# A change to a kernel

A Trainium2 kernel in raw Bass. Each change is traced through the code before it is run; then its result is given, and at the end why.

## The inputs

From the reference program:

~~~python
D_MODEL = 1024
BATCH = 1
SEQ = 512
DEPTH = 2
GRID_W = 64
CTX_LEN = 256
N_MIXERS = 4
HEAD_DIM = 64
ATTN_SCALE = HEAD_DIM ** -0.5
ROPE_THETA = 10000.0
NORM_EPS = 1e-6
Q_BLOCK = 128
N_MOD = 6
DA_HEADS = D_MODEL // (2 * HEAD_DIM)
NA_HEADS = D_MODEL // HEAD_DIM
NA_ROWS_MAX = 8
NA_COLS = 16
LRU_WIDTH = D_MODEL
LRU_BLOCK = 256
LRU_BLOCKS = LRU_WIDTH // LRU_BLOCK
LRU_CONV = 4
LRU_C = 8.0
GQA_Q_HEADS = D_MODEL // HEAD_DIM
GQA_KV_HEADS = GQA_Q_HEADS // 4
D_FF = 4 * D_MODEL
N_META = 16
BLOCK = 128
WINDOW = 128
RET_HEADS = 8
RET_QK_DIM = D_MODEL // 16
RET_V_DIM = D_MODEL // 8
ATT_Q_HEADS = 8
ATT_KV_HEADS = 2
ATT_GROUP = ATT_Q_HEADS // ATT_KV_HEADS
ATT_HEAD_DIM = D_MODEL // 16
ROPE_DIM = ATT_HEAD_DIM // 4
ROPE_THETA_2 = 500000.0
XPOS_THETA = 10000.0
D_FF_2 = 4 * D_MODEL
EPS = 1e-6
NEG_INF = -1e30
RET_QK = RET_HEADS * RET_QK_DIM
RET_V = RET_HEADS * RET_V_DIM
ATT_Q = ATT_Q_HEADS * ATT_HEAD_DIM
ATT_KV = ATT_KV_HEADS * ATT_HEAD_DIM
def setup_inputs(seed=0):
    out = dict(first_inputs(seed))
    for name, value in second_inputs(seed + 1).items():
        if name != "x":
            out[name + "_2"] = value
    return out
def setup_inputs(seed=0):
    import zlib
    import numpy as np
    out = dict(_drawn_inputs(seed))
    spreads = {}
    factors = {'norm1_g': 7.991,
     'a_q_norm_g': 8.0,
     'a_k_norm_g': 8.0,
     'a_lambda_q1': 4.96,
     'a_lambda_k1': 7.683,
     'a_lambda_q2': 4.882,
     'a_lambda_k2': 6.884,
     'a_subln_g': 3.7,
     'b_q_norm_g': 8.0,
     'b_k_norm_g': 8.0,
     'b_rpb': 23.563,
     'norm_mix_post_2': 7.536,
     'norm_ff_pre_2': 2.99,
     'norm_ff_post_2': 9.009,
     'attn_sink_2': 8.0}
    for name, (base, spread) in spreads.items():
        noise = np.random.default_rng([zlib.crc32(name.encode()), seed]).standard_normal(out[name].shape)
        drawn = base * np.exp(spread * noise) if base else spread * noise
        out[name] = jnp.asarray(drawn.astype(out[name].dtype))
    for name, factor in factors.items():
        out[name] = (out[name] * factor).astype(out[name].dtype)
    return out
~~~

## The kernel

This version passes the check below. Parts that the changes do not touch are left out, as marked.

~~~python
import itertools
from contextlib import ExitStack
import numpy as np
import concourse.bass as bass
from concourse import mybir
F32 = mybir.dt.float32
F32R = mybir.dt.float32r
ALU = mybir.AluOpType
ACT = mybir.ActivationFunctionType
AX = mybir.AxisListType.X
P = 128
D = 1024
KT = D // P
N_LAT, N_CTX, N_META = 512, 256, 16
N_ALL = N_LAT + N_CTX
N_HYB = N_META + N_LAT
HD = 64
SCALE = HD ** -0.5
# ... lines 19 to 22 left out
REL_W = N_LAT + N_HYB
# ... lines 24 to 33 left out
class Tokens:
    def __init__(self, *spans):
        self.spans, self.n, self.tiles = spans, spans[-1][1], []
        for s, (lo, hi) in enumerate(spans):
            odd = (hi - lo) % P
            for a, n in ([(lo, odd)] if odd else []) + [(a, P) for a in range(lo + odd, hi, P)]:
                self.tiles.append((s, a, n))
    def rows(self, span):
# ... lines 42 to 47 stand in the diff
    def wait_ge(self, sem, value):
        return self
    def matmul(self, *a, **k):
        return self
    transpose = activation = tensor_tensor = tensor_scalar = scalar_tensor_tensor = matmul
    tensor_reduce = tensor_copy = reciprocal = memset = bn_stats = bn_aggr = dma_start = matmul
class Signals:
# ... lines 55 to 58 left out
    def tick(self, sem, *events, by=1):
        if sem not in self.sems:
            self.sems[sem] = self.new("s_" + sem)
        self.count[sem] = self.count.get(sem, 0) + by
        here = (self.sems[sem], self.count[sem])
        self.newest[sem.split("_")[0]] = here
        for event in events:
            self.place[event] = here
        return self.sems[sem], by
    def at(self, *event):
        return self.place.get(event, (None, 0))
# ... lines 70 to 75 left out
    def wait_ge(self, sem, value):
        if value > self.passed.get(id(sem), 0):
            self.passed[id(sem)] = value
            self.engine.wait_ge(sem, value)
# ... lines 80 to 117 left out
    for _ in pieces:
# ... lines 119 to 173 left out
    for _ in range(tiles):
# ... lines 175 to 177 left out
def program(nc, t):
    stack = ExitStack()
    with stack:
# ... lines 181 to 202 left out
        SCR = sb("scratch", [P, 6, N_ALL], F32, o_scr)
# ... lines 204 to 208 left out
        SHARED = con("shape_constants", t["con_shared"].shape[1])
        VEC = con("vectors", N_VEC)
        ident, perm_axial = SHARED[:, 0:128], SHARED[:, 128:256]
        outside = [SHARED[:, 256 + 32 * i:288 + 32 * i] for i in range(3)]
        ones, pair_ones, quarters = SHARED[:, 352:353], SHARED[:, 353:355], SHARED[:, 355:357]
# ... lines 214 to 223 left out
        RI = con("row_inverse_rms", 6)
# ... lines 225 to 227 left out
        HI_ = con("head_inverse_rms", 2 * 48)
# ... lines 229 to 237 left out
        HYB = N_HYB * 4
# ... lines 239 to 244 left out
        HID = [sb(f"hidden_{n}", [P, KT, N_ALL], F32R, o_r + i * HB) for i, n in enumerate(("hi", "lo"))]
# ... lines 246 to 263 left out
        OA = sb("window_out_T", [P, 4, N_HYB], F32, o_r + KT * HYB)
        RQ = sb("ret_q", [P, 2, N_HYB], F32, o_z)
        RK = sb("ret_k", [P, 2, N_HYB], F32, o_z + 2 * HYB)
        RV = [sb(f"ret_v{i}", [P, 5, 256], F32, o_z + 4 * HYB + i * 5120) for i in range(2)]
        DEC = [sb(f"decay{i}", [P, REL_W], F32, o_z + 4 * HYB + 10240 + i * REL_W * 4) for i in range(3)]
        SD = sb("ret_scores", [P, 2, 5, 272], F32, o_scr)
        DEC.append(sb("decay3", [P, REL_W], F32, o_scr + 10 * 272 * 4))
        RSQ = sb("ret_squares", [P, 2, 272], F32, o_scr + 10 * 272 * 4 + REL_W * 4)
        AQ = sb("win_q", [P, 4, N_HYB], F32, o_z)
        AK = sb("win_k", [P, N_HYB], F32, o_z + 4 * HYB)
        AV = sb("win_v", [P, 5, P], F32, o_z + 6 * HYB)
# ... lines 275 to 278 left out
        TMP = sb("hybrid_tmp", [P, 4, N_HYB], F32, o_lcl)
# ... lines 280 to 286 left out
        W_S = SCR[:, :, :].rearrange("p a b -> p (a b)")
        WS = [[W_S[:, 416 * (2 * i + s):416 * (2 * i + s) + 416] for s in range(2)] for i in range(2)]
        WWT = [W_S[:, 1664 + 512 * s:1664 + 512 * s + 512] for s in range(2)]
# ... lines 290 to 295 left out
        tick, at, note = signals.tick, signals.at, signals.note
# ... lines 297 to 301 left out
        ROW_TILES = [(N_META + P * i, P) for i in range(4)] + [(0, N_META)]
# ... lines 303 to 323 left out
        def geometry(qi):
            if qi == 4:
                return 0, N_META, [0], near_meta
            ts = [i for i in (qi - 1, qi, qi + 1) if 0 <= i < 4]
            a = P * (ts[0] - qi + 1)
            return N_META + P * qi, P, ts, near[:, a:a + P * len(ts)]
        def ret_var(g, span, part):
            c = 12 * ((2 * g + span) % 2) + 6 * part
            return RVAR[:, c:c + 6].rearrange("p (s t) -> p s t", s=2)
        def ret_before(layer, g, span):
            return (layer, g, 0) if span else (layer, g - 1, 1)
        def w_small(i, j, nq, n=1):
# ... lines 336 to 391 left out
        def tensor_program(e):
# ... lines 393 to 401 left out
            def take(*job):
                b = idle.pop(0)
                if holder[b] is not None:
                    e.wait_ge(*at("free", *holder[b]))
                holder[b] = job
                bank_of[job] = b
                return BANK[b]
# ... lines 409 to 463 left out
            def wide_weights(keys):
                pair = [weight(key) for key in keys]
# ... lines 466 to 468 left out
            def product_N(job, weights, xhi, xlo, tiles, ready, last):
                pair, h, l = weights
                view = take(*job)
                for t_, lo in enumerate(tiles):
                    to = 2 * P * t_
                    for k in range(KT):
                        if t_ == 0:
# ... lines 476 to 479 left out
                        for i, (a, b) in enumerate(((h, xhi), (h, xlo), (l, xhi))):
                            m = e.matmul(view[:, to:to + 2 * P], b[:, k, lo:lo + P], a[k // 4][:, k % 4, :],
                                         start=(k == 0 and i == 0), stop=(k == KT - 1 and i == 2))
                    if t_ == len(tiles) - 1:
# ... lines 484 to 488 left out
            def statistics(norm, span):
                e.wait_ge(*at("sum", norm, KT - 2, span))
                e.wait_ge(*at("sq", norm, KT - 1, span))
# ... lines 492 to 498 stand in the diff
            def broadcast(norm, span):
                a = norm_tokens(norm).spans[span][0]
# ... lines 501 to 507 stand in the diff
                return lambda k: [(part, norm, k, span) for part in ("hh", "hl") for span in range(2)]
# ... lines 509 to 539 left out
            def modulation(layer, m_from, m_to, by_pairs):
                def turn_rows(m0):
                    view = take("modc", layer, m0)
# ... lines 543 to 625 left out
            def project_heads(layer, g, w, ready):
# ... lines 627 to 629 left out
                def finish(hh, kind):
# ... lines 631 to 633 left out
                    if (hh, kind) == (0, 0):
                        stat.append(take("hs", layer, g))
                    for i, (_, lo, n) in enumerate(tok[kind].tiles):
# ... lines 637 to 639 left out
                    if layer == 0:
                        job = ("rot", layer, g, hh, kind)
                        view = take(*job)
# ... lines 643 to 664 left out
                for hh in range(2):
                    e.wait_ge(*at("hi48", layer, g))
                    for span, (a, _) in enumerate(ALL.spans):
                        job = ("ks", layer, g, hh, span)
                        view = take(*job)
# ... lines 670 to 678 stand in the diff
                note("pe", "projected", layer, g, "pe")
            def diff_units(g, fill, tail):
                b = g % 2
                def score(i):
                    hh, qt = DIFF[i]
                    e.wait_ge(*at("kd", 0, g, 1))
                    def scores(view, j, a, c):
                        r = slice(HD * j, HD * j + HD)
                        return e.matmul(view[:, 0:c - a], QK[b][r, hh, P * qt:P * qt + P], QK[b][r, 2 + hh, a:c],
                                        start=True, stop=True)
                    upper = take("s", 0, g, i, 0)
                    if qt < 4:
                        both = take("s", 0, g, i, 2)
                        scores(upper, 0, 0, N_LAT).then_inc(*tick("pe_scoreu", ("s", 0, g, i, 0)))
                        scores(both[:, 256:512], 1, N_LAT, N_ALL).then_inc(*tick("pe_scorel", ("half", 0, g, i)))
                        lower = take("s", 0, g, i, 1)
# ... lines 695 to 697 left out
                    else:
                        lower = take("s", 0, g, i, 1)
# ... lines 700 to 704 left out
                def turn_weights(i):
                    e.wait_ge(*at("w", 0, g, i))
                    for part, kts in enumerate((range(first_key(DIFF[i][1]) // P, 4), range(4, 6))):
                        if kts:
                            job = ("t", 0, g, i, part)
                            view = take(*job)
                            for k in kts:
                                m = e.transpose(view[:, P * (k - kts[0]):P * (k - kts[0]) + P],
                                                SCR[:, 2 + i % 2, P * k:P * k + P], ident)
                            m.then_inc(*tick("pe_turn", job))
# ... lines 715 to 725 left out
                def turn_out(i):
# ... lines 727 to 729 left out
                    e.transpose(view[:, 0:P], ON[i % 2], ident).then_inc(*tick("pe_value", ("ot", 0, g, i)))
# ... lines 731 to 734 left out
            def near_units(g, fill, tail):
                b = g % 2
                def score(i):
                    tt, qt = NEAR[i]
                    e.wait_ge(*at("kd", 1, g, 1))
                    views = [take("s", 1, g, i, s) for s in range(2)]
# ... lines 741 to 750 left out
                def turn_weights(i):
                    for s in range(2):
# ... lines 753 to 756 left out
                        m.then_inc(*tick("pe_turn", ("t", 1, g, i, s)))
# ... lines 758 to 820 left out
            def rotate(job, x, perm, copied, tok):
                e.wait_ge(*copied)
                e.wait_ge(*at("tables"))
                for span, (lo, hi) in enumerate(tok.spans):
                    view = take(*job, span)
# ... lines 826 to 828 left out
            def hybrid_layer(layer):
                w_in, tok, units = f"w_in{layer}", kept(layer), WINDOW[layer]
                ready = normed(("pre", layer))
                starts = [lo for lo, _ in ROW_TILES]
                def ret_project(g):
# ... lines 834 to 837 left out
                    for part in range(3):
                        yield from product_N(("rv", layer, g, part), weights, U_HI, U_LO,
                                             starts[2 * part:2 * part + 2], ready, part == 2)
                        if part == 0:
                            for kind, dst in ((0, RQ), (1, RK)):
# ... lines 843 to 850 left out
                def ret_scores(g, span):
# ... lines 852 to 854 left out
                        e.wait_ge(*at("rr", layer, g, kind))
                    for j, (k0, nk) in enumerate(ROW_TILES):
# ... lines 857 to 863 stand in the diff
                            close("rs", layer, g, span, j, s)
                def ret_values(g, span):
                    lo, hi = tok.spans[span]
                    e.wait_ge(*at("rvd", layer, g, 2))
                    for s in range(2):
# ... lines 869 to 877 stand in the diff
                    a = tok.spans[span][0]
                    view = take("rst", layer, g, span)
                    for s in range(2):
# ... lines 881 to 887 stand in the diff
                    a = tok.spans[span][0]
                    e.wait_ge(*at("rvp", layer, g, span))
                    for s in range(2):
                        job = ("rb", layer, g, span, s)
# ... lines 892 to 898 stand in the diff
                def ret_units(g, fill):
                    ret_scores(g, 0)
# ... lines 901 to 928 left out
                def win_project(*tiles):
                    for i in tiles:
                        x, of = (AQ[:, i, :], tok) if i < 4 else (AK, HYBRID)
# ... lines 932 to 936 left out
                run(product_T(("wv", layer), (w_in, 29), U_HI, U_LO, HYBRID, ready))
                e.wait_ge(*at("wvx", layer))
# ... lines 939 to 946 stand in the diff
                            *(gate_retention(m_) for m_ in range(4, KT)))
                def score(i):
# ... lines 949 to 955 stand in the diff
                    e.wait_ge(*at("wr", layer, 4))
# ... lines 957 to 977 stand in the diff
                    view = take("o", 2, layer, i)
# ... lines 979 to 989 stand in the diff
                for stage in sweep(len(units), (score, nothing, turn_weights, values, nothing, nothing), fill):
                    stage()
# ... lines 992 to 1027 left out
        def scalar_program(e):
# ... lines 1029 to 1035 left out
            def split_up_to(i):
                while split_to[0] <= i and split_to[0] < len(order):
                    n = split_to[0]
                    split_to[0] += 1
                    if order[n][1]:
# ... lines 1041 to 1045 left out
                        e.activation(whi[s % N_SPLIT][:, 0:kt, :], raw[n % N_RAW][:, 0:kt, :], ACT.Copy).then_inc(
# ... lines 1047 to 1061 left out
            def square(norm, k, span, x, *done):
# ... lines 1063 to 1066 left out
                if k == 0:
                    for s in over:
                        e.wait_ge(*at("stat", before, s))
                    to = SCR[:, 5, lo:hi]
                else:
# ... lines 1072 to 1075 left out
                    to = SCR[:, square_row(norm, k), lo:hi]
                e.activation(to, x[:, lo:hi], ACT.Square).then_inc(*tick("act_norm", ("sq", norm, k, span)))
# ... lines 1078 to 1104 left out
            def first_norm():
                norm = ("n1", 0)
                for k in range(KT):
# ... lines 1108 to 1110 left out
                    to = SCR[:, 3 + k % 2, :] if k else SCR[:, 5, :]
                    e.activation(to, x_all(k, N_ALL), ACT.Square).then_inc(
# ... lines 1113 to 1122 left out
                for k in range(KT):
# ... lines 1124 to 1126 left out
                    e.activation(FIRST_ROWS[k % 2], view_of("mod0", k)[:, 0:2 * P], ACT.Copy).then_inc(
# ... lines 1128 to 1133 left out
            def modulation(layer, m_from, m_to, by_pairs):
                for m0 in range(m_from, m_to, 2):
# ... lines 1136 to 1140 left out
                    e.activation(ROWS, view_of("mod", layer, m0)[:, 0:2 * P], ACT.Copy).then_inc(
                        *tick("act_mod", ("rows", layer, m0), ("free", "mod", layer, m0)))
                    yield 1.6 if by_pairs else 0.8
            def project_heads(layer, g, w):
# ... lines 1145 to 1167 left out
                for part in range(3):
# ... lines 1169 to 1173 left out
                    tiles = view_of(*job).rearrange("p (j c) -> p j c", c=2 * P)
# ... lines 1175 to 1177 left out
                    e.activation(V[b][:, 2 * part:2 * part + 2, :], tiles, ACT.Copy).then_inc(
# ... lines 1179 to 1185 left out
            def diff_units(g, fill, tail):
# ... lines 1187 to 1211 left out
                def turn_weights(i):
                    e.wait_ge(*(at("o", 0, g, i - 1) if i else at("o", 0, g - 1, 11)))
                    for part, (a, c) in enumerate(ALL.spans):
                        if a >= first_key(DIFF[i][1]):
                            job = ("t", 0, g, i, part)
                            e.wait_ge(*at(*job))
                            e.activation(WT[:, a:c], view_of(*job)[:, 0:c - a], ACT.Copy).then_inc(
# ... lines 1219 to 1235 left out
            def near_units(g, fill, tail):
# ... lines 1237 to 1242 left out
                def turn_weights(i):
                    e.wait_ge(*(at("o", 1, g, i - 1) if i else at("o", 1, g - 1, 7)))
                    for s in range(2):
                        job = ("t", 1, g, i, s)
                        e.wait_ge(*at(*job))
                        e.activation(NWT[s], view_of(*job), ACT.Copy).then_inc(
                            *tick("act_attn", ("wt", 1, g, i, s), ("free", *job)))
                def turn_out(i):
# ... lines 1251 to 1253 left out
                    e.activation(OT[:, k, 0:N_LAT].rearrange("p (r c) -> p c r", c=GRID_W)[:, 16 * qt:16 * qt + 16, :],
                                 view_of("o", 1, g, i)[:, 0:P].rearrange("p (c r) -> p c r", r=8), ACT.Copy).then_inc(
# ... lines 1256 to 1259 left out
            def attention_layer(layer, side):
# ... lines 1261 to 1263 left out
                def head_split(k):
                    e.wait_ge(*at("projected", layer, 3, "pe"))
                    e.wait_ge(*at("head", layer, k))
                    e.activation(H_HI[:, k, 0:tok.n], OT[:, k, 0:tok.n], ACT.Copy).then_inc(
# ... lines 1268 to 1287 left out
            def mlp(name, hid, tok, ends, w1, w2, finish, side=()):
                side = iter(side)
                a, n = tok.spans[0][0], tok.n
                for q in range(4):
                    for m in range(KT):
# ... lines 1293 to 1295 left out
                        for span, (lo, hi) in enumerate((ends if first else tok).spans):
# ... lines 1297 to 1300 left out
                            e.activation(SCR[:, j, lo:hi], view_of(*job)[:, 0:hi - lo], ACT.Relu).then_inc(
# ... lines 1302 to 1304 left out
                        e.activation(hid[0][:, m, a:n], SCR[:, 2 + j, a:n], ACT.Copy).then_inc(
# ... lines 1306 to 1329 left out
            def hybrid_layer(layer):
# ... lines 1331 to 1340 left out
                def ret_project(g):
                    b = g % 2
                    for kind, dst, sc in ((0, RQ, SCALE), (1, RK, 1.0)):
                        def evacuate(span, lo, hi):
# ... lines 1345 to 1348 left out
                            e.activation(dst[:, b, lo:hi], view_of(*job)[:, 0:hi - lo], ACT.Copy, scale=sc).then_inc(
# ... lines 1350 to 1374 left out
                def ret_out(g, span):
                    lo, hi = tok.spans[span]
                    for s in range(2):
                        job = ("ro", layer, g, span, s)
                        e.wait_ge(*at(*job))
                        e.activation(OR[:, 2 * g + s, lo:hi], view_of(*job)[:, 0:hi - lo], ACT.Copy).then_inc(
                            *tick("act_attn", ("ror", layer, g, span, s)))
                        e.wait_ge(*at("rst", *ret_before(layer, g, span)))
                        e.activation(RSQ[:, s, 0:hi - lo], view_of(*job)[:, 0:hi - lo], ACT.Square).then_inc(
                            *tick("act_attn", ("rsq", layer, g, span, s), ("free", *job)))
                def ret_units(g, fill):
                    for span in range(2):
# ... lines 1387 to 1389 left out
                        for part, (lo, hi) in enumerate(() if g or span else HYBRID.spans):
                            job = ("bc", ("pre", layer), part)
                            e.wait_ge(*at(*job))
                            e.activation(RBC[:, lo:hi], view_of(*job)[:, 0:hi - lo], ACT.Copy).then_inc(
# ... lines 1394 to 1408 left out
                def win_project(*tiles):
                    for i in tiles:
                        x, of = (AQ[:, i, :], tok) if i < 4 else (AK, HYBRID)
                        def evacuate(span, lo, hi):
                            job = ("win", layer, i, span)
                            e.wait_ge(*at("prod", *job))
                            e.activation(x[:, lo:hi], view_of(*job)[:, 0:hi - lo], ACT.Copy, scale=SCALE).then_inc(
# ... lines 1416 to 1420 left out
                run(product_T((w_in, 29), HYBRID))
                e.wait_ge(*at("wvt", layer, 0))
# ... lines 1423 to 1428 stand in the diff
                            *(gate_retention(m_) for m_ in range(4, KT)))
                def score(i):
                    pr = units[i][0]
                    while pr not in projected:
                        fill(0.1)
                def expo(i):
                    _, nq, ts, _ = geometry(units[i][1])
                    for s in range(2):
                        x = WS[i % 2][s][0:nq, 0:17 + P * len(ts)]
                        e.wait_ge(*at("max", 2, layer, i, s))
                        e.activation(x, x, ACT.Exp, bias=w_small(i, s, nq), accum_out=w_small(i, 2 + s, nq)).then_inc(
                            *tick("act_attn", ("w", 2, layer, i, s)))
                def turn_weights(i):
                    _, nq, ts, _ = geometry(units[i][1])
                    if i:
                        e.wait_ge(*at("o", 2, layer, i - 1))
# ... lines 1445 to 1453 stand in the diff
                    q0, nq, _, _ = geometry(qi)
                    e.wait_ge(*at("o", 2, layer, i))
                    e.activation(OA[:, pr, q0:q0 + nq], view_of("o", 2, layer, i)[:, 0:nq], ACT.Copy).then_inc(
# ... lines 1457 to 1462 left out
                for m_ in range(KT):
                    e.activation(OR_HI[:, m_, first:], OR[:, m_, first:], ACT.Copy).then_inc(*tick("act_split", ("rh", layer, m_)))
                for m_ in range(4):
                    e.activation(OA_HI[:, m_, first:], OA[:, m_, first:], ACT.Copy).then_inc(*tick("act_split", ("ah", layer, m_)))
                def mixed_high(k):
                    e.wait_ge(*at("prod", "branch", layer, KT - 1, 0, 1))
                    e.wait_ge(*at("mixed", layer, k))
                    e.activation(OR_HI[:, k, first:], OR[:, k, first:], ACT.Copy).then_inc(
# ... lines 1471 to 1486 left out
                def mixed(m_, span):
# ... lines 1488 to 1490 left out
                    e.activation(MO[:, m_, lo:hi], view_of(*job)[:, 0:hi - lo], ACT.Copy).then_inc(
# ... lines 1492 to 1501 left out
                def finish(q, m, span):
                    lo, hi = tok.spans[span]
                    if q == 0:
                        job = ("w2", ("ffn", layer), q, m, span)
                        e.wait_ge(*at("prod", *job))
                        e.activation(OR[:, m, lo:hi], view_of(*job)[:, 0:hi - lo], ACT.Copy).then_inc(
# ... lines 1508 to 1543 left out
        def vector_program(e):
# ... lines 1545 to 1568 left out
            def product_N(key, tiles):
                split_ahead(number[key])
                yield from cost_N(tiles)
# ... lines 1572 to 1575 left out
            def mean_square(norm, span):
# ... lines 1577 to 1590 left out
                m.then_inc(*tick("dve_norm", ("rs", norm, span), ("free", "stat", norm, span)))
            def rows_for_retention(layer):
                for span in range(2):
                    mean_square(("pre", layer), span)
# ... lines 1595 to 1601 stand in the diff
                for span in range(2):
                    e.wait_ge(*at("stat", norm, span))
                    e.wait_ge(*at("rs", ("post", layer - 1), span))
                    view = view_of("stat", norm, span)
                    for i, _, n in norm_tokens(norm).rows(span):
                        m = e.tensor_scalar(RE[0:n, i:i + 1], view[0:n, i:i + 1], 1.0 / D, EPS, ALU.mult, ALU.add)
                    m.then_inc(*tick("dve_norm", ("re", layer), ("free", "stat", norm, span)))
                e.wait_ge(*at("re", layer))
                for i, _, n in tiles:
                    m = e.scalar_tensor_tensor(out=RE[0:n, i:i + 1], in0=RE[0:n, i:i + 1], scalar=EPS,
                                               in1=RE[0:n, i:i + 1], op0=ALU.mult, op1=ALU.mult)
                m.then_inc(*tick("dve_norm", ("guard", layer)))
            def normalise(norm, span):
# ... lines 1615 to 1617 left out
                def low(k):
                    e.wait_ge(*at("hh", norm, k, span))
                    e.scalar_tensor_tensor(
                        out=H_LO[:, k, lo:hi], in0=SCR[:, k % 2, lo:hi],
                        scalar=mod(layer, 0 if name == "n1" else 3, k, s), in1=H_HI[:, k, lo:hi].bitcast(F32),
                        op0=ALU.add, op1=ALU.subtract).then_inc(*tick("dve_norm", ("hl", norm, k, span)))
                e.wait_ge(*at("bc", norm, span))
                for k in range(KT):
                    if k > 1:
                        e.wait_ge(*at("hl", norm, k - 2, span))
                    e.scalar_tensor_tensor(
                        out=SCR[:, k % 2, lo:hi], in0=x_all(k, hi)[:, lo:hi], scalar=GS[:, 2 * k + s:2 * k + s + 1],
                        in1=view_of("bc", norm, span)[:, 0:hi - lo], op0=ALU.mult, op1=ALU.mult).then_inc(
                        *tick("dve_norm", ("nt", norm, k, span), ("free", "bc", norm, span)))
# ... lines 1632 to 1635 left out
            def low_part(norm, k, span):
# ... lines 1637 to 1639 left out
                e.scalar_tensor_tensor(
                    out=U_LO[:, k, lo:hi], in0=x_hyb(k)[:, lo:hi], scalar=gain, in1=U_HI[:, k, lo:hi].bitcast(F32),
                    op0=ALU.mult, op1=ALU.subtract).then_inc(*tick("dve_norm", ("hl", norm, k, span)))
            def post_norm(norm, span, behind):
# ... lines 1644 to 1646 left out
                for k in range(KT):
# ... lines 1648 to 1654 left out
                    if k % 2 == 0:
                        e.wait_ge(*at("pt", norm, k, span))
                        e.tensor_tensor(x, x, tmp, ALU.add).then_inc(*tick("dve_norm", ("px", norm, k, span)))
# ... lines 1658 to 1662 left out
            def turn(post, norm, count, last, splits):
# ... lines 1664 to 1668 left out
                tiles = [post_norm(post, span, norm) if post else normalise(norm, span) if rows else iter(())
# ... lines 1670 to 1703 left out
            def first_norm():
                norm = ("n1", 0)
                for k in range(1, KT - 1):
                    e.wait_ge(*at("sq", norm, k))
                    e.wait_ge(*at("sum", norm, k - 1))
                    e.tensor_tensor(SCR[:, 5, :], SCR[:, 5, :], SCR[:, 3 + k % 2, :], ALU.add).then_inc(
# ... lines 1710 to 1725 left out
                def low(k):
# ... lines 1727 to 1731 left out
                    m.then_inc(*tick("dve_norm", ("hl", norm, k, 0), ("hl", norm, k, 1)))
# ... lines 1733 to 1754 left out
            def gain_scale(norm):
# ... lines 1756 to 1766 left out
                m.then_inc(*tick("dve_norm", ("gs", norm)))
                e.wait_ge(*at("gs", norm))
            def add_residual(layer, v, k, job, span, a, b, events, *earlier):
# ... lines 1770 to 1772 left out
                e.scalar_tensor_tensor(out=x_all(k, b)[:, a:b], in0=view_of(*job, span)[:, 0:b - a],
                                       scalar=mod(layer, v, k, stream(a)), in1=x_all(k, b)[:, a:b], op0=ALU.mult,
                                       op1=ALU.add).then_inc(*tick("dve_norm", *events, ("free", *job, span)))
            def project_heads(layer, g, w):
                tok = {0: q_tokens(layer), 1: ALL}
                b = g % 2
                r1, r2 = SCR2[:, 0:512], SCR2[:, 512:1024]
                turned = [("xr", layer, g - 1, 1, 1)]
                def finish(hh, kind):
                    if layer == 0:
# ... lines 1783 to 1790 left out
                        e.wait_ge(*at("r2", layer, g, hh, kind))
                        e.tensor_tensor(xl, r1, r2, ALU.add).then_inc(*tick("dve_proj", ("xr", layer, g, hh, kind)))
# ... lines 1793 to 1820 left out
                e.tensor_scalar(HQ[:, 48 * b:48 * b + 48], HI_[:, 48 * b:48 * b + 48], SCALE, None, ALU.mult).then_inc(
# ... lines 1822 to 1833 left out
            def diff_units(g, fill, tail):
# ... lines 1835 to 1855 left out
                def expo(i):
                    qt = DIFF[i][1]
                    k0 = first_key(qt)
# ... lines 1859 to 1874 left out
                    e.scalar_tensor_tensor(out=SCR[:, 2 + i % 2, k0:N_ALL], in0=SCR[:, 1, k0:N_ALL], scalar=small(i, 15),
                                           in1=SCR[:, 0, k0:N_ALL], op0=ALU.mult, op1=ALU.add).then_inc(
# ... lines 1877 to 1950 left out
            def mlp(name, hid, tok, w1, w2, finish, side=()):
                side = iter(side)
                a, n = tok.spans[0][0], tok.n
                for q in range(4):
                    for m in range(KT):
# ... lines 1956 to 1961 left out
                        e.tensor_tensor(SCR[:, 2 + j, a:n], SCR[:, j, a:n], SCR[:, j, a:n], ALU.mult).then_inc(
# ... lines 1963 to 1994 left out
            def rotate(x, job, sin, j, earlier, cos_part, event, tok):
                first = tok.spans[0][0]
                r1, r2 = TMP[:, j, :], TMP[:, 2 + j, :]
# ... lines 1998 to 2005 left out
                e.tensor_tensor(x[:, first:], r1[:, first:], r2[:, first:], ALU.add).then_inc(*tick("dve_proj", event))
            def hybrid_layer(layer):
# ... lines 2008 to 2010 left out
                def centre_values(g, part, rows, nj):
                    job = ("rv", layer, g, part)
                    v = view_of(*job)[0:rows, 0:2 * P * nj].rearrange("p (j c) -> p j c", c=P)
                    sums = RSUM[0:rows, 0:2 * nj]
                    e.wait_ge(*at("prod", *job))
# ... lines 2016 to 2021 stand in the diff
                        out=RV[g % 2][0:rows, 2 * part:2 * part + nj, :].rearrange("p j (s c) -> p (j s) c", s=2),
                        in0=sums.unsqueeze(2).to_broadcast([rows, 2 * nj, P]), scalar=-1.0 / P, in1=v, op0=ALU.mult,
                        op1=ALU.add).then_inc(*tick("dve_proj", ("rvd", layer, g, part), ("free", *job)))
                def ret_project(g):
# ... lines 2026 to 2028 left out
                    for part, rows, nj in ((0, P, 2), (1, P, 2), (2, N_META, 1)):
# ... lines 2030 to 2033 left out
                        if part == 0:
                            for kind, dst in ((0, RQ), (1, RK)):
# ... lines 2036 to 2091 left out
                def ret_variance(g, span):
                    rows = tok.rows(span)
                    view = view_of("rst", layer, g, span)[:, 0:6].rearrange("p (s t) -> p s t", s=2)
                    to = ret_var(g, span, 0)
# ... lines 2096 to 2162 left out
                def evacuate_v(span, lo, hi):
                    job = ("wv", layer, span)
                    e.wait_ge(*at("prod", *job))
                    e.tensor_tensor(OA[:, 3, lo:hi], view_of(*job)[:, 0:hi - lo], RBC[:, lo:hi], ALU.mult).then_inc(
# ... lines 2167 to 2170 left out
                def score(i):
                    pr = units[i][0]
                    while pr not in projected:
                        fill(0.1)
                    q0, nq, ts, mask = geometry(units[i][1])
# ... lines 2176 to 2191 left out
                def expo(i):
                    _, nq, ts, _ = geometry(units[i][1])
                    for s in range(2):
                        e.wait_ge(*at("w", 2, layer, i, s))
                    e.reciprocal(w_small(i, 4, nq, 2), w_small(i, 2, nq, 2)).then_inc(
                        *tick("dve_attn", ("rc", 2, layer, i)))
                    e.wait_ge(*at("rc", 2, layer, i))
                    for s in range(2):
                        x = WS[i % 2][s][0:nq, 1:17 + P * len(ts)]
                        e.tensor_scalar(x, x, w_small(i, 4 + s, nq), None, ALU.mult).then_inc(
# ... lines 2202 to 2289 left out
        def pool_program(e):
# ... lines 2291 to 2303 left out
            def inverse_rms(norm, span):
# ... lines 2305 to 2310 left out
                e.tensor_tensor(RI[:, c], RS[:, c], EXPO[:, c], ALU.pow).then_inc(
                    *tick("pool_norm", ("ri", norm, span)))
            def add_tile(norm, k, span):
# ... lines 2314 to 2316 left out
                e.tensor_tensor(x, x, SCR[:, k % 2, lo:hi], ALU.add).then_inc(
# ... lines 2318 to 2336 left out
            def project_heads(layer, g):
# ... lines 2338 to 2364 left out
                for c, cost in zip((0, 12, 24, 36), cost_N(4)):
                    m = e.tensor_tensor(hi[:, c:c + 12], HS[:, c:c + 12], EXPO[:, 0:12], ALU.pow)
                    if c == 36:
                        m.then_inc(*tick("pool_proj", ("hi48", layer, g)))
# ... lines 2369 to 2410 left out
            def to_rows(k):
                x, tmp = X[:, k, N_META:N_META + N_LAT], WT[:, 0:N_LAT]
# ... lines 2413 to 2431 left out
                turn(("n2", layer), KT)
                fence("mlp", layer)
# ... lines 2434 to 2439 stand in the diff
                        for lo, hi in HYBRID.spans:
                            yield from cost_T(hi - lo)
                    for k in range(KT if layer and not g else 0):
                        add_square(("pre", layer), k, 0)
                    for part in range(3):
                        yield from cost_N((2, 2, 1)[part])
                        if part == 0:
                            for kind, dst in ((0, RQ), (1, RK)):
# ... lines 2448 to 2450 left out
                                e.tensor_tensor(TMP[:, 2 + kind, :], dst[:, b, :], tab(0), ALU.mult).then_inc(
                                    *tick("pool_proj", ("rx2", layer, g, kind)))
# ... lines 2453 to 2456 left out
                def ret_units(g, fill):
                    for span in range(2):
# ... lines 2459 to 2463 left out
                        e.tensor_tensor(ret_var(g, span, 1), ret_var(g, span, 0),
# ... lines 2465 to 2473 left out
                for g in range(4):
                    fill = Fill(6, 2 * product_cost(HYBRID) + sum(cost_N(5)) + 1.0, ret_project(g + 1)) if g < 3 else \
                        Fill(6, 4 * product_cost(tok), *(gate_retention(m_) for m_ in range(4)))
# ... lines 2477 to 2482 stand in the diff
                        x, of = (AQ[:, i, :], tok) if i < 4 else (AK, HYBRID)
                        first = of.spans[0][0]
# ... lines 2485 to 2489 left out
                        e.tensor_tensor(TMP[:, 2 + i % 2, first:], x[:, first:], tab(2)[:, first:], ALU.mult).then_inc(
                            *tick("pool_proj", ("wx2", layer, i)))
# ... lines 2492 to 2497 left out
                def score(i):
                    pr, qi = units[i]
                    while pr not in projected:
                        fill(0.1)
                    nq = geometry(qi)[1]
                    for s in range(2):
                        if i > 1:
                            e.wait_ge(*at("w", 2, layer, i - 2, s))
                        e.tensor_copy(WS[i % 2][s][0:nq, 0:1], vec("sink", 8 * layer + pr + 4 * s)[0:nq]).then_inc(
# ... lines 2507 to 2521 left out
            e.dma_start(SCR[:, 0, 0:256], t["lambdas"]).then_inc(*tick("dma_lambdas", ("lambdas",), by=16))
            e.dma_start(X[:, :, 0:N_META], t["meta"]).then_inc(*tick("dma_meta", ("meta",), by=16))
# ... lines 2524 to 2543 left out
        def sync_program(e):
            e.dma_start(VEC[:, :], t["vec"]).then_inc(*tick("dma_vec", ("vec",), by=16))
            for j in range(KT // 2):
                k = slice(2 * j, 2 * j + 2)
                e.dma_start(X[:, k, N_META:N_META + N_LAT], t["x"][:, k, :]).then_inc(*tick(f"dma_x{j}", by=16))
                e.dma_start(X[:, k, N_META + N_LAT:], t["ctx"][:, k, :]).then_inc(*tick(f"dma_x{j}", ("x", j), by=16))
# ... lines 2550 to 2569 left out
            for span, (lo, hi) in enumerate(LATE.spans):
                for k in (KT - 2, KT - 1):
                    e.wait_ge(*at("px", ("post", 1), k, span))
                e.dma_start(t["out"][:, :, lo - N_META:hi - N_META], X[:, :, lo:hi]).then_inc(
# ... lines 2574 to 2582 left out
        def _(e):
            tensor_program(TensorPort(e))
        @block.scalar
        def _(e):
            scalar_program(ScalarPort(e))
        @block.vector
        def _(e):
            vector_program(VectorPort(e))
        @block.gpsimd
        def _(e):
            pool_program(PoolPort(e))
        @block.sync
        def _(e):
# ... lines 2596 to 2618 left out
def shape_constants():
# ... lines 2620 to 2638 left out
    ones = np.ones((P, 1), f)
# ... lines 2640 to 2710 left out
    got = r.results[0]["out_0"]
    return np.ascontiguousarray(got.transpose(2, 1, 0).reshape(1, N_LAT, D))
~~~

## The check

Each version is built for the chip and then run in the instruction-level simulator with its race detector on. The run must end, and the outputs must be finite and agree with the reference within bounds. A version can fail by a data race, a semaphore race, a deadlock, NaN or inf, wrong values, a read of memory that it has not written, or a refusal by the build. The simulator fills memory that was never written with NaN and refuses most reads of bytes that still belong to an earlier tile.

## Change 1, to the kernel above

~~~diff
--- before.py
+++ after.py
@@ -42,6 +42,8 @@
         return [(i, a, n) for i, (s, a, n) in enumerate(self.tiles) if s == span]
 def spread(ap, n):
     return bass.AP(ap.tensor, ap.offset, [list(ap.ap[0]), [0, n]])
+def halves(ap):
+    return bass.AP(ap.tensor, ap.offset, [list(ap.ap[0]), list(ap.ap[1]), [0, HD]])
 class Counted:
     def then_inc(self, sem, value):
         return self
@@ -492,7 +494,7 @@
                 view = take("stat", norm, span)
                 for i, lo, n in norm_tokens(norm).rows(span):
                     for part in range(2):
-                        m = e.matmul(view[0:n, i:i + 1], SCR[:, 5 - part, lo:lo + n], ones, start=part == 0,
+                        m = e.matmul(view[:, i:i + 1], SCR[:, 5 - part, lo:lo + P], ones, start=part == 0,
                                      stop=part == 1)
                 m.then_inc(*tick("pe_row", ("stat", norm, span)))
                 close("stat", norm, span)
@@ -501,7 +503,7 @@
                 view = take("bc", norm, span)
                 e.wait_ge(*at("ri", norm, span))
                 for i, lo, n in norm_tokens(norm).rows(span):
-                    m = e.matmul(view[:, lo - a:lo - a + n], spread(RI[0:n, i:i + 1], P), ident[0:n, 0:n],
+                    m = e.matmul(view[:, lo - a:lo - a + n], spread(RI[:, i:i + 1], P), ident[:, 0:n],
                                  start=True, stop=True)
                 m.then_inc(*tick("pe_row", ("bc", norm, span)))
             def normed(norm):
@@ -670,9 +672,7 @@
                         for i, (s, lo, n) in enumerate(ALL.tiles):
                             c = 48 * b + 8 * i + 4 + 2 * hh
                             if s == span:
-                                for j in range(2):
-                                    m = e.matmul(view[HD * j:HD * j + HD, lo - a:lo - a + P],
-                                                 spread(HI_[:, c + j:c + j + 1], HD), ident, start=True, stop=True)
+                                m = e.matmul(view[:, lo - a:lo - a + P], halves(HI_[:, c:c + 2]), ident, start=True, stop=True)
                         m.then_inc(*tick("pe_row", job))
                         close(*job)
                     yield 2.0
@@ -857,7 +857,7 @@
                         views = [take("rs", layer, g, span, j, s) for s in range(2)]
                         for s in range(2):
                             r = slice(HD * s, HD * s + HD)
-                            e.matmul(views[s][0:nk, 0:hi - lo], RK[r, b, k0:k0 + nk], RQ[r, b, lo:hi], start=True,
+                            e.matmul(views[s][:, 0:hi - lo], RK[r, b, k0:k0 + P], RQ[r, b, lo:hi], start=True,
                                      stop=True).then_inc(
                                 *tick(("pe_scoreu", "pe_scorel")[s], ("rs", layer, g, span, j, s)))
                         for s in range(2):
@@ -869,9 +869,9 @@
                         job = ("ro", layer, g, span, s)
                         view = take(*job)
                         e.wait_ge(*at("sd", layer, g, span, s))
-                        for j, (k0, nk) in enumerate(ROW_TILES):
-                            m = e.matmul(view[:, 0:hi - lo], RV[g % 2][0:nk, j, P * s:P * s + P],
-                                         SD[0:nk, s, j, 0:hi - lo], start=(j == 0), stop=(j == 4))
+                        for j in range(5):
+                            m = e.matmul(view[:, 0:hi - lo], RV[g % 2][:, j, P * s:P * s + P],
+                                         SD[:, s, j, 0:hi - lo], start=(j == 0), stop=(j == 4))
                         m.then_inc(*tick("pe_value", job))
                         close(*job)
                 def ret_statistics(g, span):
@@ -881,7 +881,7 @@
                         e.wait_ge(*at("rsq", layer, g, span, s))
                         for t_, (_, lo, n) in enumerate(tok.rows(span)):
                             c = 3 * s + t_
-                            m = e.matmul(view[0:n, c:c + 1], RSQ[:, s, lo - a:lo - a + n], ones, start=True, stop=True)
+                            m = e.matmul(view[:, c:c + 1], RSQ[:, s, lo - a:lo - a + P], ones, start=True, stop=True)
                     m.then_inc(*tick("pe_row", ("rst", layer, g, span)))
                     close("rst", layer, g, span)
                 def ret_broadcast(g, span):
@@ -892,7 +892,7 @@
                         view = take(*job)
                         for t_, (_, lo, n) in enumerate(tok.rows(span)):
                             m = e.matmul(view[:, lo - a:lo - a + n],
-                                         spread(ret_var(g, span, 1)[0:n, s, t_:t_ + 1], P), ident[0:n, 0:n], start=True,
+                                         spread(ret_var(g, span, 1)[:, s, t_:t_ + 1], P), ident[:, 0:n], start=True,
                                          stop=True)
                         m.then_inc(*tick("pe_row", job))
                         close(*job)
@@ -939,8 +939,8 @@
                 for part, tiles in enumerate((ROW_TILES[0:4], ROW_TILES[4:5])):
                     job = ("wvt", layer, part)
                     view = take(*job)
-                    for i, (lo, c) in enumerate(tiles):
-                        m = e.transpose(view[0:c, P * i:P * i + P], OA[:, 3, lo:lo + c], ident)
+                    for i, (lo, _) in enumerate(tiles):
+                        m = e.transpose(view[:, P * i:P * i + P], OA[:, 3, lo:lo + P], ident)
                     m.then_inc(*tick("pe_turn", job))
                     close(*job)
                 fill = Fill(3 * len(units) + 1, 7 * product_cost(tok) + 3.0, win_project(1, 2, 3),
@@ -949,7 +949,7 @@
                     pr, qi = units[i]
                     while pr not in projected:
                         fill(0.1)
-                    q0, nq, ts, _ = geometry(qi)
+                    q0, _, ts, _ = geometry(qi)
                     k0, nb = N_META + P * ts[0], P * len(ts)
                     views = [take("s", 2, layer, i, s) for s in range(2)]
                     e.wait_ge(*at("wr", layer, pr))
@@ -957,21 +957,20 @@
                     for to, a, n in ((0, 0, N_META), (N_META, k0, nb)):
                         for s in range(2):
                             r = slice(HD * s, HD * s + HD)
-                            m = e.matmul(views[s][0:nq, to:to + n], AQ[r, pr, q0:q0 + nq], AK[r, a:a + n], start=True,
+                            m = e.matmul(views[s][:, to:to + n], AQ[r, pr, q0:q0 + P], AK[r, a:a + n], start=True,
                                          stop=True)
                             if to:
                                 m.then_inc(*tick(("pe_scoreu", "pe_scorel")[s], ("s", 2, layer, i, s)))
                     for s in range(2):
                         close("s", 2, layer, i, s)
                 def turn_weights(i):
-                    _, nq, ts, _ = geometry(units[i][1])
+                    ts = geometry(units[i][1])[2]
                     for s in range(2):
-                        view, x = take("t", 2, layer, i, s), WS[i % 2][s][0:nq]
+                        view, x = take("t", 2, layer, i, s), WS[i % 2][s]
                         e.wait_ge(*at("n", 2, layer, i, s))
-                        for j in range(len(ts)):
-                            e.transpose(view[:, P * j:P * j + nq], x[:, 17 + P * j:17 + P * j + P], ident[0:nq, 0:nq])
-                        e.transpose(view[0:N_META, 384:384 + nq], x[:, 1:17], ident[0:nq, 0:nq]).then_inc(
-                            *tick("pe_turn", ("t", 2, layer, i, s)))
+                        for j, at_ in enumerate([17 + P * j for j in range(len(ts))] + [1]):
+                            m = e.transpose(view[:, P * j:P * j + P], x[:, at_:at_ + P], ident)
+                        m.then_inc(*tick("pe_turn", ("t", 2, layer, i, s)))
                         close("t", 2, layer, i, s)
                 def values(i):
                     _, nq, ts, _ = geometry(units[i][1])
@@ -979,11 +978,11 @@
                     e.wait_ge(*at("wt", 2, layer, i, 0))
                     e.wait_ge(*at("wt", 2, layer, i, 1))
                     e.wait_ge(*at("wvd", layer))
-                    keys = [(4, N_META, 384)] + [(j, P, P * n) for n, j in enumerate(ts)]
-                    for k, (j, nk, c) in enumerate(keys):
+                    keys = [(4, P * len(ts))] + [(j, P * n) for n, j in enumerate(ts)]
+                    for k, (j, c) in enumerate(keys):
                         for s in range(2):
                             r = slice(HD * s, HD * s + HD)
-                            m = e.matmul(view[r, 0:nq], AV[0:nk, j, r], WWT[s][0:nk, c:c + nq], start=(k == 0),
+                            m = e.matmul(view[r, 0:nq], AV[:, j, r], WWT[s][:, c:c + nq], start=(k == 0),
                                          stop=(k == len(ts)))
                     m.then_inc(*tick("pe_value", ("o", 2, layer, i)))
                     close("o", 2, layer, i)
@@ -1423,6 +1422,7 @@
                 e.activation(AV[:, 0:4, :], view_of("wvt", layer, 0).rearrange("p (j c) -> p j c", c=P),
                              ACT.Copy).then_inc(*tick("act_proj", ("free", "wvt", layer, 0)))
                 e.wait_ge(*at("wvt", layer, 1))
+                e.wait_ge(*at("wvz", layer))
                 e.activation(AV[0:N_META, 4, :], view_of("wvt", layer, 1)[0:N_META, 0:P], ACT.Copy).then_inc(
                     *tick("act_proj", ("wvd", layer), ("free", "wvt", layer, 1)))
                 fill = Fill(3 * len(units) + 1, 7 * product_cost(tok) + 3.0, win_project(1, 2, 3),
@@ -1445,9 +1445,9 @@
                     for s in range(2):
                         view, to = view_of("t", 2, layer, i, s), WWT[s]
                         e.wait_ge(*at("t", 2, layer, i, s))
-                        e.activation(to[:, 0:P * len(ts)].rearrange("p (j c) -> p j c", c=P)[:, :, 0:nq],
-                                     view[:, 0:P * len(ts)].rearrange("p (j c) -> p j c", c=P)[:, :, 0:nq], ACT.Copy)
-                        e.activation(to[0:N_META, 384:384 + nq], view[0:N_META, 384:384 + nq], ACT.Copy).then_inc(
+                        n = P * len(ts) + P
+                        e.activation(to[:, 0:n].rearrange("p (j c) -> p j c", c=P)[:, :, 0:nq],
+                                     view[:, 0:n].rearrange("p (j c) -> p j c", c=P)[:, :, 0:nq], ACT.Copy).then_inc(
                             *tick("act_attn", ("wt", 2, layer, i, s), ("free", "t", 2, layer, i, s)))
                 def turn_out(i):
                     pr, qi = units[i]
@@ -1595,7 +1595,8 @@
                 e.wait_ge(*at("rs", ("pre", layer), 1))
                 e.tensor_scalar(RE[:, 0:5], RS[:, 0:5], EPS, None, ALU.mult)
                 e.reciprocal(R2[:, 0:5], RS[:, 0:5]).then_inc(*tick("dve_norm", ("r2", layer)))
-                e.wait_ge(*at("r2", layer))
+                e.memset(SD[:, :, 4, :], 0.0).then_inc(*tick("dve_norm", ("sdz", layer)))
+                e.wait_ge(*at("sdz", layer))
             def guard(layer):
                 norm, m = ("ff", layer), None
                 tiles = [row for span in range(2) for row in norm_tokens(norm).rows(span)]
@@ -2016,6 +2017,8 @@
                     for other in OTHERS:
                         e.wait_ge(*at("rets", layer, g - 2, other))
                     e.wait_ge(*(at("rvd", layer, g, part - 1) if part else at("rvd", layer, g - 1, 2)))
+                    if part == 2:
+                        e.wait_ge(*at("rvz", layer))
                     e.tensor_reduce(sums, v, AX, ALU.add).then_inc(*tick("dve_proj", ("rsum", layer, g, part)))
                     e.wait_ge(*at("rsum", layer, g, part))
                     e.scalar_tensor_tensor(
@@ -2434,6 +2437,9 @@
             def hybrid_layer(layer):
                 tok, units = kept(layer), WINDOW[layer]
                 fence("ret", layer)
+                for i in range(2):
+                    m = e.memset(RV[i][:, 4, :], 0.0)
+                m.then_inc(*tick("pool_proj", ("rvz", layer)))
                 def ret_project(g):
                     b = g % 2
                     for kind in range(2 if g else 0):
@@ -2477,6 +2483,7 @@
                     ret_units(g, fill)
                     fill.rest()
                 fence("win", layer)
+                e.memset(AV[:, 4, :], 0.0).then_inc(*tick("pool_proj", ("wvz", layer)))
                 projected, turned = set(), [(None, 0), (None, 0)]
                 def win_project(*tiles):
                     for i in tiles:
~~~

### Trace

1. The hunks in order.
 - `halves`: new AP helper, [partition], [1,2], [0,64].
 - `statistics`: output on 128 partitions, stationary SCR columns `lo:lo + P`.
 - `broadcast`: contraction over all 128 rows of RI, with `ident[:, 0:n]`.
 - `ks`: two column-tile matmuls become one with `halves(HI_[:, c:c+2])`.
 - `ret_scores`: RK `k0:k0 + P`, all view rows.
 - `ret_values`: K=128 over RV and SD for j=4 too.
 - `ret_statistics`: RSQ slice is P wide.
 - `ret_broadcast`: all rows of ret_var part 1.
 - `wvt`: full 128-column transposes.
 - Window `score`, `turn_weights`, `values`: full shapes; the meta block moves from column 384 to `P * len(ts)`.
 - Scalar: wait `wvz`, and one copy of width `n` into WWT.
 - Vector: memset of `SD[:, :, 4, :]`, event `sdz`; wait `rvz` before part 2.
 - Pool: memsets of `RV[i][:, 4, :]` (`rvz`) and `AV[:, 4, :]` (`wvz`).

2. `halves`. Does column m of the stationary operand pick the right scalar? m = 64j + x reads `HI_[:, c+j]`. The product gives out[m, n] = HI_[n, c+j], exactly what the two old matmuls put on rows 64j..64j+63. The result is 128 rows by 128 columns and only reads SBUF; the columns c, c+1 are the same as before. Closed.

3. `statistics`. Do lo:lo+P columns leave the span? `Tokens` puts the odd tile first. SD's width of 272 and N_HYB=528 fit spans of 272 and 256, so the tiles are (0,16),(16,128),(144,128). The odd tile reads columns 0:128 of rows 5 and 4, inside span 0, whose `sum` and `sq` are waited on. Later tiles already had n=128. Each column still gets start then stop before the next column's start; clearing bits does not clear data. The extra output rows are finite sums of squares, and the consumers printed take `view[0:n, ...]`.

4. `broadcast`. With n=16, rows 16..127 of RI column 0 now meet zeros of ident, so a NaN or inf there would spoil the row. Who writes them? Pool computes `RI[:, c]` from `RS[:, c]` on all partitions. RS column 0 has earlier content from norms whose token tiles have 128 rows, ("n1", 0) the first of them; those are mean squares plus an epsilon, hence positive. The unchanged `e.reciprocal(R2[:, 0:5], RS[:, 0:5])` reads the same rows. The exact writes of `mean_square` are left out. The full-row pow would itself have made NaN or inf in the passing version, so finite RI is supported by a printed instruction. The `ri` wait orders the write.

5. `ret_scores`. For j=4, k0=0: `RK[r, b, 0:128]` lies inside 528 columns, and `rr` is waited on for both kinds. For j=3, k0=400 ends at 528. The two heads use separate banks from `take`, so two row tiles do not share a bank.

6. `ret_values`, j=4. Rows 16..127 of RV and SD enter the sum. SD's rows there are zeroed by the vector memset, RV's by the pool memset. Is the SD memset safe over SCR? Bytes 4352..5440 and 9792..10880 lie in SCR rows 1 (3072..6144) and 3 (9216..12288). It comes after both `mean_square` calls, which consume `stat` for both spans; `statistics` itself waits for sum KT-2 and sq KT-1, so the square rows have been consumed. Decay3 starts at 10880 and is missed by the memset. Would a later SD write race with it? Vector waits on `sdz` before going on, and the PE waits on `sd`. Replacing the `r2` wait is harmless: both events tick dve_norm, and `sdz` is the higher count. Window weights overwrite this region, but `rows_for_retention(layer)` runs again per layer. The call site is left out; in layer 1 the squares live in the same scratch bytes, so scores cannot properly precede the statistics.

7. RV. Two pool memsets share one increment, on the second. Each Q7 core handles its own partitions in order, and the second completes only when all cores have finished, so the first has too. Vector waits on `rvz` at part 2 before writing rows 0:16 of slot 4; the PE waits on `rvd` part 2, which lies behind that wait. Slots 0..3 are untouched. The preceding owner of these bytes is handled by `fence("ret", layer)`, whose body is left out. RV[0] and RV[1] slot 4 are both zeroed, so g=0..3 are covered, and only 16 rows are rewritten later.

8. `ret_statistics` and `ret_broadcast`. RSQ columns 0:128 lie inside the 272 written for the meta tile; in other spans the last tile ends at hi-a. For `ret_var`, rows 16..127 of t=0 must be finite. Pool's pow takes `ret_var(g, span, 1), ret_var(g, span, 0)` whole, 128 rows and all three t columns, already before the change. A never-written input would have failed the check as a read of memory not written, and a zero input would have given inf there. The initial write is left out, so this closes on the printed full-tile read rather than on a seen memset. `rvp` is waited on.

9. `wvt`. Part 1 transposes `OA[:, 3, 0:128]` into 128 rows; `wvx` covers OA. The copy still takes rows 0:16 only. `AV[:, 4, :]` sits at o_z+4·HYB+6272..6784, inside RV[1]. The memset must follow the last retention read of RV[1]; it stands after pool's `fence("win", layer)`. ACT waits on `wvz` before writing rows 0:16, and `wvd` then orders both for the PE.

10. Window `score`. qi=4 takes `AQ[r, pr, 0:128]`; qi=3 ends at 400+128=528. Widths reach 16+384=400, within the bank of 512.

11. Window `turn_weights`. Three questions.
 - Column bounds: for three ts the starts are 17, 145, 273, then 1; the last band column is 400 < 416. The view reaches 512 columns, one bank. For qi=4 the starts are 17 and 1, ending at 145, all exponentiated and normalised for the live rows.
 - Rows nq..127 when qi=4: WS rows 16..127 are stale. WS bytes 0..6656 lie inside SD (0..10880), whose slots hold scores or the new zeros, or else they hold an older unit's weights. These are finite. Their images land in columns nq and up, which ACT does not copy.
 - Ordering: the stale rows come from earlier vector writes, and the wait on `n` puts the PE behind them. Pool's sink write touches column 0 only, and the transposes begin at 1.

12. `values`. Block `P * len(ts)` of WWT holds, on rows 0..15, meta weights, and on rows 16..127, band weights from x[:, 17:129]. Those meet `AV[16:128, 4, :]`, zeroed in step 9, so nothing is added twice. ACT writes `to[:, 0:n]`, n = 256, 384 or 512, on all 128 rows, matching WWT's 512 columns and every column range read. `keys` has len(ts)+1 entries, so stop at k == len(ts) is the last. WWT reuse is guarded by `o` of i-1.

13. Weighing. No fault follows from the printed lines. The riskiest new access is the full-row read of ret_var in `ret_broadcast`: it closes on pool's unchanged full-tile pow. Next are the pool memsets against earlier occupants of o_z, behind fences with unseen bodies. If something did fail, NaN from unset rows or a race at a fence would come first. The forecast is that the version passes.

Verdict before the run: it passes the check (chance of passing: 83 in 100).

### Result

The version was refused by the build.

~~~text
AssertionError: matmul: the stationary operand (lhsT) lowers to [[96, 128], [1, 2], [0, 64]], which must be a [K, M] pattern with exactly one free dimension (got 3 dims including the partition dim); slice or rearrange lhsT so its free dims merge (the compiler back end: "RHS AP can only have one free dimension")
  line 818, in diffusion_layer: attention_layer(layer, side1)
  line 779, in attention_layer: run(project_heads(layer, 0, w, ready))
  line 120, in run: for _ in pieces:
  line 675, in project_heads: m = e.matmul(view[:, lo - a:lo - a + P], halves(HI_[:, c:c + 2]), ident, start=True, stop=True)
~~~

## Trying a fix

The build refuses the `ks` matmul in `project_heads` (line 675), called for layer 0. Its stationary operand is `halves(HI_[:, c:c + 2])`, which lowers to [[96, 128], [1, 2], [0, 64]]: 96 is the row step of HI_ (2 * 48 columns), 128 the partition count, and [1, 2] and [0, 64] are two free dimensions. They cannot merge, since two merging dimensions need an outer step of inner step times count, here 0 * 64 = 0, not 1. Change 1 set this off by adding `halves`; step 2 checked only the values. A repair needs a stationary operand with one free dimension. `spread` gives [0, 64] for one column, so one matmul per j does it without a new staging tile or wait. The other changed stationary operands each have one free dimension, so the full-shape edits elsewhere stay.

~~~diff
--- before.py
+++ after.py
@@ -43,6 +43,4 @@
 def spread(ap, n):
     return bass.AP(ap.tensor, ap.offset, [list(ap.ap[0]), [0, n]])
-def halves(ap):
-    return bass.AP(ap.tensor, ap.offset, [list(ap.ap[0]), list(ap.ap[1]), [0, HD]])
 class Counted:
     def then_inc(self, sem, value):
@@ -673,5 +671,7 @@
                             c = 48 * b + 8 * i + 4 + 2 * hh
                             if s == span:
-                                m = e.matmul(view[:, lo - a:lo - a + P], halves(HI_[:, c:c + 2]), ident, start=True, stop=True)
+                                for j in range(2):
+                                    m = e.matmul(view[HD * j:HD * j + HD, lo - a:lo - a + P],
+                                                 spread(HI_[:, c + j:c + j + 1], HD), ident, start=True, stop=True)
                         m.then_inc(*tick("pe_row", job))
                         close(*job)
~~~

Each stationary operand becomes [[96, 128], [0, 64]], one free dimension, and the two matmuls fill rows 0..63 and 64..127 exactly as in the passing version; the increment stays on the last one. The patch adds no memory and no wait. The risk lies in what the refusal hid: NaN or inf in rows 16..127 of `RI` or `ret_var`, or a race of the new memsets with earlier owners of their bytes. The trace found neither, so passing is likely. Chance of passing: 80 in 100.

The patched version passed the check.

The run confirms that the build accepts the two `spread` operands and that the full-shape hunks left in place pass with them; the patched version was not run on a chip. The patch cures the fault for the check. It gives up one part of the change, the merged `ks` matmul. No printed line shows another operand of this kind to mend. No run tested any other hunk alone, so none is proven by itself.

## Why change 1 failed

The rule that decides the case is the build's own, stated in its message: a matmul's stationary operand is a [K, M] pattern with exactly one free dimension. No single step and count gives 64 copies of one column followed by 64 of the next. Before the change, `spread` of a single column, with one matmul for each 64 rows of the view, kept these lines within the rule. The refusal came before the hybrid layer was built, so it said nothing about the hunks there.

On a chip. The build refuses this version, so no program exists and nothing reaches a chip.

The trace in hindsight. Step 2 went wrong. It found the values right and ended with "Closed", without asking whether the pattern is legal as a stationary operand. Step 1 had already written it down as "[partition], [1,2], [0,64]". The printed code gave a cue: `spread` produces a single free pair, and the kernel before the change used two matmuls with 64-row outputs.

Step 13 named the `ret_var` read as the riskiest access, and NaN or a race at a fence as the likely first failure, and forecast a pass; the build refused the version before either could show. Step 6 inferred the order of the SD memset in layer 1 from the need for statistics, although the call site is not printed. Steps 4 and 8 lean on Pool's full-row pow to argue that the extra rows of `RI` and `ret_var` are finite. That does not follow from the earlier pass: no matmul of `broadcast` or `ret_broadcast` read those rows for a 16-row tile before the change, so an inf there need not have reached an output, and the lines that write `RS` and `ret_var` part 0 are left out. The patched version keeps that memset and the `ret_var` read, and passes the check.

To carry over. When a change gives a matmul's stationary operand a new access pattern, check that its free dimensions fold into one [step, count] pair; a repeat of step 0 inside a step of 1 does not, even though the element values come out right.
